# A change to a kernel

A Trainium2 kernel in raw Bass. Each change is traced through the code before it is run; then its result is given, and at the end why.

## The inputs

From the reference program:

~~~python
D_MODEL = 1024
BATCH = 1
SEQ = 256
DEPTH = 2
CHUNK = 64
EPS = 1e-6
N_A = DEPTH // 2
N_B = DEPTH - N_A
A_CHUNK = 128
A_DFF = 2 * D_MODEL
A_GROUPS = 8
A_GROUP_DIM = A_DFF // A_GROUPS
B_HEADS = 16
B_HEAD_DIM = D_MODEL // B_HEADS
N_LEFT_CHUNKS = 8
BAND = (N_LEFT_CHUNKS + 1) * CHUNK
MAX_REL = 256
ATTN_SCALE = B_HEAD_DIM ** -0.5
NEG_INF = -1e30
FFN_HIDDEN = -(-8 * D_MODEL // (3 * 256)) * 256
DEPTH_2 = 1
MEM_LEN = 256
HEAD_DIM = 64
NSA_HEADS = 8
NSA_KV_HEADS = 2
NSA_GROUP = NSA_HEADS // NSA_KV_HEADS
SB_HEADS = 8
MIX_WIDTH = (NSA_HEADS + SB_HEADS) * HEAD_DIM
CMP_LEN = 32
CMP_STRIDE = 16
CMP_HIDDEN = 256
SEL_BLOCK = 64
SEL_TOPK = 16
WINDOW = 512
Q_BLOCK = 128
ROT_DIM = HEAD_DIM // 4
ROPE_THETA = 500000.0
MEM_HEADS = 4
D_FF = 2816
NORM_EPS = 1e-6
NEG = -1e30
FORCE_SCORE = 1e4
KV_W = NSA_KV_HEADS * HEAD_DIM
IN_COLS = sum(IN_SPLITS)
_drawn_inputs = setup_inputs
def setup_inputs(seed=0):
    out = dict(first_inputs(seed))
    for name, value in second_inputs(seed + 1).items():
        if name != "x":
            out[name + "_2"] = value
    return out
def setup_inputs(seed=0):
    import zlib
    import numpy as np
    out = dict(_drawn_inputs(seed))
    spreads = {}
    factors = {'a_sgu_norm': 5.47,
     'kv_norm': 8.0,
     'b_norm': 8.0,
     'b_rel_bias': 5.303,
     'ffn_norm': 2.988,
     'nsa_q_norm_2': 8.0,
     'nsa_kc_norm_2': 8.0,
     'nsa_ks_norm_2': 8.0,
     'nsa_kw_norm_2': 8.0,
     'cmp_pos_k_2': 8.0,
     'cmp_pos_v_2': 3.128,
     'mem_x_norm_2': 8.0,
     'mem_kv_norm_2': 8.0,
     'mem_q_norm_2': 8.0,
     'mem_k_norm_2': 8.0,
     'ffn2_norm_2': 3.257}
    for name, (base, spread) in spreads.items():
        noise = np.random.default_rng([zlib.crc32(name.encode()), seed]).standard_normal(out[name].shape)
        drawn = base * np.exp(spread * noise) if base else spread * noise
        out[name] = __import__('jax').numpy.asarray(drawn.astype(out[name].dtype))
    for name, factor in factors.items():
        out[name] = (out[name] * factor).astype(out[name].dtype)
    return out
~~~

## The kernel

This version passes the check below. Parts that the changes do not touch are left out, as marked.

~~~python
from contextlib import ExitStack
import numpy as np
import concourse.bass as bass
from concourse import mybir
P = 128
F32 = mybir.dt.float32
F32R = mybir.dt.float32r
I32 = mybir.dt.int32
ALU = mybir.AluOpType
ACT = mybir.ActivationFunctionType
AX_X = mybir.AxisListType.X
TOK = 256
TT = TOK // P
D = 1024
KD = D // P
HEAD = 64
# ... lines 17 to 19 left out
A_DFF = 2048
A_GROUPS = 8
# ... lines 22 to 37 left out
BLK = 512
# ... lines 39 to 46 left out
Z_Q, Z_KC, Z_VC, Z_KS, Z_VS, Z_KW, Z_VW, Z_G, Z_SQ, Z_SK, Z_SV = (
# ... lines 48 to 54 left out
def build(nc, ins, out):
# ... lines 56 to 60 left out
        for c0 in list(range(start, n_cols, BLK)) + list(range(0, start, BLK)):
# ... lines 62 to 84 left out
    U_WOUT = by_rows(ins["a_w_out"], A_DFF)
    U_FFN = [ffn_units(ins["ffn_w_gate_up"][0], ins["ffn_w_gate_up"][0], FFN, ins["ffn_w_down"][0])]
# ... lines 87 to 98 left out
    U_MOUT = by_rows(ins["w_out_2"], D)
# ... lines 100 to 114 left out
    def banks(k):
        n_at[0] += k
        return n_at[0] - k
# ... lines 118 to 120 left out
    def ffn_numbers(with_memory=False):
        tr = splits(4)
# ... lines 123 to 137 left out
    def banks_list(n):
        return list(range(banks(n), n_at[0]))
    T_NORM_A = splits(4)
    C_WIN = blocks(8)
    MIX_ORDER = []
    for gp in range(5):
        if gp < 4:
# ... lines 145 to 150 stand in the diff
    C_WOUT = blocks(2)
    F = [ffn_numbers()]
# ... lines 153 to 155 left out
    N_KT = banks(4)
    C_Q = blocks(2)
    N_QT = banks(4)
# ... lines 159 to 164 left out
    F.append(ffn_numbers())
    T_MIX2 = splits(4)
# ... lines 167 to 175 stand in the diff
    N_SB += banks_list(2)
    N_CKT = banks(1)
    N_SB += banks_list(2)
    N_CS = banks(2)
    N_SB += banks_list(2)
    N_CP = banks(1)
    N_SB += banks_list(2)
    N_CO = banks(2)
    N_SB += banks_list(2)
# ... lines 185 to 194 stand in the diff
    C_MEMO = blocks(2)
    F.append(ffn_numbers())
    with ExitStack() as ctx:
        def sb(name, shape, dt=F32, where=ctx):
            return where.enter_context(nc.sbuf_tensor(name, shape, dt))
        def sem(name):
            return ctx.enter_context(nc.semaphore(name))
        acc = [ctx.enter_context(nc.psum_tensor(f"acc{i}", [P, BLK], F32)) for i in range(4)]
        tb = [ctx.enter_context(nc.psum_tensor(f"turn{i}", [P, BLK], F32)) for i in range(4)]
# ... lines 204 to 206 left out
        xt = [sb("xt0", [P, 2, KD, TOK], F32R)]
        with ExitStack() as s:
            xt.append(sb("xt1", [P, 2, KD, TOK], F32R, where=s))
        with ExitStack() as s:
            mqk = sb("mqk", [P, TT, 8, HEAD], where=s)
# ... lines 212 to 217 stand in the diff
        ident = sb("ident", [P, P])
        gain_rows = sb("gain_rows", [P, 2, D])
# ... lines 220 to 228 left out
        tiny = sb("tiny", [P, 1])
        mgain = sb("mgain", [P, 2, HEAD])
        with ExitStack() as s:
            uv = sb("uv", [P, TT, 2 * A_DFF], where=s)
            sgu_gain = sb("sgu_gain", [P, A_DFF], where=s)
            w_sp = sb("w_sp", [P, A_GROUPS, P], where=s)
            w_spr = sb("w_spr", [P, TT, A_GROUPS, P], where=s)
            b_sp = sb("b_sp", [P, A_GROUPS], where=s)
            vss = sb("vss", [P, TT, 4], where=s)
            mixed = sb("mixed", [P, BLK], where=s)
# ... lines 239 to 256 left out
        with ExitStack() as s:
            z = sb("z", [P, TT, IN_COLS], where=s)
            sqt = sb("sqt", [P, 4, TOK], where=s)
            skt = sb("skt", [P, 4, TOK], where=s)
# ... lines 261 to 282 left out
            mx2 = sb("mx2", [P, 12, 4], where=s)
            nm2 = sb("nm2", [P, 12, 4], where=s)
            sum2 = sb("sum2", [P, 2, TT, 8], where=s)
            rs2 = sb("rs2", [P, 2, TT, 8], where=s)
            with ExitStack() as s2:
                cmp_hl = [sb(f"cmp_{x}", [P, 2, 16, 32], F32R, where=s2) for x in ("high", "low")]
            pt2 = sb("pt2", [P, 2, BLK], where=s)
# ... lines 290 to 297 stand in the diff
            nm3 = sb("nm3", [P, 4, 4], where=s)
            sum3 = sb("sum3", [P, TT, 4], where=s)
            rs3 = sb("rs3", [P, TT, 4], where=s)
        nr = work[:, 0:1536].rearrange("p (t h d) -> p t h d", t=TT, d=HEAD)
# ... lines 302 to 305 left out
        sc_sw = work[:, 0:1536].rearrange("p (b n) -> p b n", b=3)
# ... lines 307 to 314 left out
        s_used = sem("weights_used")
# ... lines 316 to 318 left out
        s_read = sem("acc_read")
        s_turned = sem("bank_filled")
        s_thi = sem("turned_high")
        s_tfree = sem("bank_read")
# ... lines 323 to 329 left out
        s_spr = sem("spatial_scaled")
        s_prod = sem("mixed_ready")
# ... lines 332 to 346 left out
        s_hsq = sem("head_squares")
        s_hrs = sem("head_rstd")
# ... lines 349 to 351 left out
        s_chid = sem("cmp_hidden")
# ... lines 353 to 361 left out
        s_mq = sem("mem_q_ready")
        s_dch = sem("vector_chain")
        s_pch = sem("pool_chain")
        s_out = sem("stored")
# ... lines 366 to 372 stand in the diff
            return g if g <= G_FINAL else g - 1
        def xt_rows(buf, hl, t, q):
            return xt[buf][:, hl, 4 * q:4 * q + 4, t * P:(t + 1) * P]
        def pair(src, hl, k):
            first = src(hl, k)
            return bass.AP(first.tensor, first.offset, [list(first.ap[0]), [1, BLK]])
        def rev(ap, n):
            return bass.AP(ap.tensor, ap.offset + n - 1, [list(x) for x in ap.ap[:-1]] + [[-1, n]])
        def spread(ap, dims):
            return bass.AP(ap.tensor, ap.offset, [list(ap.ap[0])] + dims)
# ... lines 383 to 393 left out
        ITEMS_SW = ITEMS2 + items_of(4, which=1)
# ... lines 395 to 397 left out
        def _(sp):
            for t in range(TT):
                sp.dma_start(X[:, t, :], ins["x"][0, t * P:(t + 1) * P, :]).then_inc(s_x[t], 16)
            for u, (kt, n, parts) in enumerate(units):
# ... lines 402 to 404 left out
                for c0, src in parts:
                    w = src.ap[-1][1]
                    sp.dma_start(slot[:, :, c0:c0 + w], src).then_inc(s_loaded[u % RAW], 16)
            for t in range(TT):
                if t == 0:
                    sp.wait_ge(s_row, 8)
                else:
                    sp.wait_ge(s_read, F[3]["cd"] + 2)
# ... lines 413 to 415 left out
        def _(pool):
            chain = [0]
            def link(i):
                chain[0] += 1
                i.then_inc(s_pch, 1)
                pool.wait_ge(s_pch, chain[0])
# ... lines 422 to 446 left out
            def rsqrt_of(dst, src, n, width, ready, value, done):
                pool.wait_ge(ready, value)
                link(nc.gpsimd.tensor_scalar(src, src, 1.0 / width, EPS, ALU.mult, ALU.add))
                nc.gpsimd.tensor_tensor(dst, src, halfpow[0:src.shape[0], 0:n], ALU.pow).then_inc(done, 1)
                finished[done] = finished.get(done, 0) + 1
                pool.wait_ge(done, finished[done])
# ... lines 453 to 492 left out
            pool.wait_ge(s_read, F[0]["cd"] + 2)
# ... lines 494 to 502 left out
            pool.wait_ge(s_tfree, F[1]["norm"][0] + 4)
            pool.dma_start(xn[:], ins["mem_2"][0].rearrange("(t p) d -> p t d", p=P)).then_inc(s_meml, 16)
            for i, name in enumerate(("mem_q_norm_2", "mem_k_norm_2")):
                pool.dma_start(mgain[:, i], across(ins[name], HEAD)).then_inc(s_meml, 16)
# ... lines 507 to 513 left out
            pool.wait_ge(s_read, F[2]["cd"] + 2)
# ... lines 515 to 525 left out
            rsqrt_of(hrs[:, 0:24], hss[:, 0:24], 24, HEAD, s_hsq, 1, s_hrs)
            for i in range(6):
                if i == 2:
                    rsqrt_of(hrs[0:32, 24:25], hss[0:32, 24:25], 1, HEAD, s_hsq, 2, s_hrs)
                t, half, nk, js, _ = ITEMS2[i]
                a3 = sc2[:, i % 2, :].rearrange("p (h k) -> p h k", h=len(js))
                pool.wait_ge(s_sig, 2 * i + 1)
# ... lines 533 to 541 stand in the diff
            done = [0]
            def split_to(n):
                for u in range(done[0], min(n, N_UNITS)):
                    kt, w, _ = units[u]
                    act.wait_ge(s_loaded[u % RAW], arrived[u])
                    if u >= RING:
                        act.wait_ge(s_used, u - RING + 1)
                    nc.scalar.activation(w_hi[:, u % RING, 0:kt * w], raw[:, u % RAW, 0:kt * w],
                                         ACT.Copy).then_inc(s_hi, 1)
                done[0] = max(done[0], n)
# ... lines 552 to 558 left out
            def high(n, dst):
                act.wait_ge(s_turned, n + 1)
                src = tb[n % 4][:]
                if len(dst.shape) == 3:
                    src = src.rearrange("p (k n) -> p k n", k=dst.shape[1])
                nc.scalar.activation(dst, src, ACT.Copy).then_inc(s_thi, 1)
# ... lines 565 to 575 left out
            def ffn(f):
                u0, c0, tr = U_FFN[f][0], F[f]["c"], F[f]["tr"]
                for b in range(FFN_NB):
                    act.wait_ge(s_used, u0 + 2 * b + 2)
                    if b >= 2:
                        act.wait_ge(s_read, c0 + b - 1)
# ... lines 582 to 595 left out
            def softmax(items, k0, scores, negmax, sums, weights_at={}):
                for i, (t, half, nk, js, which) in enumerate(items):
                    if i in weights_at:
                        split_to(weights_at[i])
                    act.wait_ge(s_max, k0 + i + 1)
                    for e, j in enumerate(js):
                        seg = scores[:, i % scores.shape[1], e * nk:(e + 1) * nk]
                        last = nc.scalar.activation(seg, seg, ACT.Exp, bias=negmax[:, i, e:e + 1],
                                                    accum_out=sums(t, j, half, which))
                    last.then_inc(s_exp, 1)
# ... lines 606 to 608 left out
            split_to(1)
            high_rows(T_NORM_A, 0, 0)
# ... lines 611 to 616 stand in the diff
                    last = nc.scalar.activation(uv[:, t, (b + 4) % 8 * BLK:((b + 4) % 8 + 1) * BLK],
# ... lines 618 to 628 stand in the diff
            norm_stage(R_KV, 1, F[0]["cd"], T_KV, U_KV)
            for b in range(6):
# ... lines 631 to 635 left out
                act.wait_ge(s_used, u_done)
                if b >= 4:
                    act.wait_ge(s_turned, N_KT + 2 * (b - 4) + 2)
# ... lines 639 to 641 left out
                last.then_inc(s_read, 1)
# ... lines 643 to 665 left out
            for b in range(6):
                n = min(BLK, IN_COLS - b * BLK)
                act.wait_ge(s_used, U_MIN + 2 * b + 2)
# ... lines 669 to 671 left out
                last.then_inc(s_read, 1)
# ... lines 673 to 680 left out
            act.wait_ge(s_read, C_MIN + 6)
            nc.scalar.activation(gate[:], z[:, :, Z_G:Z_G + 24], ACT.Sigmoid).then_inc(s_gate, 1)
            act.wait_ge(s_turned, N_CHID + 1)
            nc.scalar.activation(hidg[:], tb[N_CHID % 4][0:32, :].rearrange("p (i m) -> p i m", i=2),
                                 ACT.Gelu_apprx_tanh).then_inc(s_chid, 1)
            split_to(U_MKV + 2)
            order = attention_order(6)
            for i in range(6):
                if i == 3:
                    act.wait_ge(s_used, U_MKV + 2)
                    for t in range(TT):
                        src = acc[2 * (C_MKV % 2) + t]
                        nc.scalar.activation(mqk[:, t, 4:8, :], src[:, 0:256].rearrange("p (h d) -> p h d", d=HEAD),
# ... lines 694 to 702 stand in the diff
                act.wait_ge(s_turned, n + 1)
                if i >= 2:
                    act.wait_ge(s_tfree, N_SB[order.index(("P", i - 2))] + 1)
                else:
# ... lines 707 to 713 stand in the diff
            norm_stage(R_MEMX, 5, C_MO, T_MX, U_MQ, (1, 1, 1))
            act.wait_ge(s_used, U_MQ + 1)
            for t in range(TT):
                last = nc.scalar.activation(mqk[:, t, 0:4, :], acc[2 * (C_MQ % 2) + t][:, 0:256].rearrange(
                    "p (h d) -> p h d", d=HEAD), ACT.Copy)
            last.then_inc(s_read, 1)
            split_to(U_MQ + 4)
            softmax(ITEMS3, K_MATT, sc3, nm3, lambda t, j, half, w: sum3[:, t, 2 * j + half:2 * j + half + 1])
# ... lines 722 to 725 left out
        def _(dve):
# ... lines 727 to 729 left out
            def link(i):
                chain[0] += 1
                i.then_inc(s_dch, 1)
                dve.wait_ge(s_dch, chain[0])
            def split_to(n):
                for u in range(done[0], min(n, N_UNITS)):
                    kt, w, _ = units[u]
                    dve.wait_ge(s_hi, u + 1)
                    V.tensor_tensor(w_lo[:, u % RING, 0:kt * w], raw[:, u % RAW, 0:kt * w],
                                    w_hi[:, u % RING, 0:kt * w].bitcast(F32), ALU.subtract).then_inc(s_lo, 1)
                done[0] = max(done[0], n)
            def low(n, m, dst, hi):
# ... lines 742 to 745 left out
                V.tensor_tensor(dst, src, hi.bitcast(F32), ALU.subtract).then_inc(s_tfree, 1)
            def low_pair(n, m, src, k):
                low(n, m, pair(src, 1, k), pair(src, 0, k))
# ... lines 749 to 785 left out
            def ffn(f):
                (u0, ud), c0 = U_FFN[f], F[f]["c"]
                tr = F[f]["tr"]
                for b in range(FFN_NB):
# ... lines 790 to 793 left out
                    last.then_inc(s_read, 1)
# ... lines 795 to 804 left out
            def copy_bank(n, dst, cols=BLK):
                dve.wait_ge(s_turned, n + 1)
                V.tensor_copy(dst, tb[n % 4][:, 0:cols]).then_inc(s_tfree, 1)
            def softmax(items, ns, k0, scores, bias, mx, negmax, pt, beside={}):
                n_buf = scores.shape[1]
                for n, (what, i) in zip(ns, attention_order(len(items), n_buf - 1)):
                    if what == "P" and i in beside:
                        beside[i]()
                    t, half, nk, js, _ = items[i]
                    nh = len(js)
                    if what == "S":
                        dve.wait_ge(s_turned, n + 1)
                        s3 = scores[:, i % n_buf, :].rearrange("p (h k) -> p h k", h=nh)
                        p3 = tb[n % 4][:].rearrange("p (h k) -> p h k", h=nh)
                        b = bias(items[i])
                        if b is None:
                            V.tensor_scalar(s3, p3, SCALE, None, ALU.mult).then_inc(s_tfree, 1)
                        else:
                            V.scalar_tensor_tensor(s3, p3, SCALE, b, ALU.mult, ALU.add).then_inc(s_tfree, 1)
                        dve.wait_ge(s_tfree, n + 1)
                        link(V.tensor_reduce(mx[:, i, 0:nh], s3, AX_X, ALU.max))
                        V.tensor_scalar(negmax[:, i, 0:nh], mx[:, i, 0:nh], -1.0, None, ALU.mult).then_inc(s_max, 1)
                    else:
                        if i >= 2:
                            dve.wait_ge(s_pv, k0 + i - 1)
                        copy_bank(n, pt[:, i % 2, :])
            for t in range(TT):
                scaled(X, R_A, G_A, t)
            split_to(1)
            low_rows(T_NORM_A, 0, 0)
# ... lines 835 to 840 stand in the diff
                    for t in range(TT):
                        seg = uv[:, t, A_DFF + b * BLK:A_DFF + (b + 1) * BLK]
                        link(V.tensor_tensor_reduce(mixed[:], seg, seg, 1.0, 0.0, ALU.mult, ALU.add,
                                                    vss[:, t, b:b + 1]))
# ... lines 845 to 872 stand in the diff
            norm_stage(1, F[0]["cd"], U_KV - 1, None, R_KV, G_KV, T_KV)
            for t in range(TT):
# ... lines 875 to 893 left out
            for half in range(2):
                for t in range(TT):
                    dst = xn[:, t, half * BLK:(half + 1) * BLK].rearrange("p (h d) -> p h d", d=HEAD)
                    V.tensor_tensor(dst, acc[2 * half + t][:].rearrange("p (h d) -> p h d", d=HEAD),
                                    spread(rs1[:, t, 8 * half:8 * half + 8], [[1, 8], [0, HEAD]]),
                                    ALU.mult).then_inc(s_o, 1)
# ... lines 900 to 936 left out
            for t in range(TT):
# ... lines 938 to 944 left out
                else:
                    r.then_inc(s_hsq, 1)
# ... lines 947 to 949 left out
            dve.wait_ge(s_tfree, N_CSEL + 1)
            for i in range(2):
                for g in range(2):
                    V.tensor_tensor(cmp_g[:, i, :, 16 * g:16 * g + N_CMP],
                                    spread(cmp_a[:, i, g, :], [[1, 16], [8, N_CMP]]),
                                    spread(pe_t[:, i, :], [[1, 16], [0, N_CMP]]), ALU.add).then_inc(s_cg, 1)
            split_to(U_MIN + 12)
            dve.wait_ge(s_hrs, 1)
            dve.wait_ge(s_trig, 2)
            link(V.tensor_copy(trig[:, :, :, 1, :], trig[:, :, :, 0, :]))
            for t in range(TT):
                for i, (h0, nh, c0) in enumerate(parts):
                    heads = nr[:, t, h0:h0 + nh, :]
# ... lines 963 to 975 left out
            def rope(x, t, nh, a, b, rows=P):
                x16 = x[:, :, 0:ROT]
                for y, i in ((a, 1), (b, 0)):
                    cs = spread(trig[0:rows, i, t, :, :], [[0, nh], [1, ROT]])
                    link(V.tensor_tensor(y, x16, cs, ALU.mult))
# ... lines 981 to 990 stand in the diff
                r = rope(nr[:, t], t, 12, rot_a, rot_b)
                if t == 0:
# ... lines 993 to 998 stand in the diff
                V.tensor_copy(dst, tb[(N_HEADS + i) % 4][:].rearrange("p (j t n) -> p j t n", j=2, t=2)
                              ).then_inc(s_tfree, 1)
            copy_bank(N_HEADS + 2, kkt[:].rearrange("p k n -> p (k n)"))
            dve.wait_ge(s_turned, N_CHT + 1)
            turned_hid = tb[N_CHT % 4]
            V.tensor_copy(hid[:].rearrange("p m n -> p (m n)"), turned_hid[:, 0:64])
            for m in range(2):
                for g in range(2):
                    last = V.tensor_copy(hidrep[:, m, g * 64:(g + 1) * 64].rearrange("p (j n) -> p j n", j=4),
# ... lines 1008 to 1013 stand in the diff
            def per_head(ap):
                return spread(ap, [[1, 8], [0, HEAD]])
# ... lines 1016 to 1019 left out
            def compressed_heads():
                n = N_CKV
                dve.wait_ge(s_turned, n + 1)
                V.tensor_copy(kcn[:, 2, :], tb[n % 4][0:32, 0:HEAD]).then_inc(s_tfree, 1)
                dve.wait_ge(s_tfree, n + 1)
                link(V.tensor_tensor(kcn[:, 0, :], kcn[:, 2, :], kcn[:, 2, :], ALU.mult))
                V.tensor_reduce(hss[0:32, 24:25], kcn[:, 0, :], AX_X, ALU.add).then_inc(s_hsq, 1)
                dve.wait_ge(s_turned, n + 2)
                V.tensor_tensor(vbd[:], spread(tb[(n + 1) % 4][:], [[0, 8], [1, HEAD]]),
                                spread(heads_of[:], [[1, 8], [0, HEAD]]), ALU.mult).then_inc(s_tfree, 1)
            def compressed_keys():
                dve.wait_ge(s_hrs, 2)
# ... lines 1032 to 1036 left out
            def compressed_scores():
                for g in range(2):
                    n = N_CS + g
                    dve.wait_ge(s_turned, n + 1)
                    V.tensor_tensor(shares[:, :, g],
                                    tb[n % 4][:, 0:P].rearrange("p (t j n) -> p t j n", t=2, j=4),
                                    spread(cmp_add[:], [[16, 2], [0, 4], [1, 16]]), ALU.add).then_inc(s_tfree, 1)
                dve.wait_ge(s_tfree, N_CS + 2)
                link(V.tensor_reduce(cmx[:], rows, AX_X, ALU.max))
                V.tensor_tensor(rows, rows, spread(cmx[:], [[1, 16], [0, 16]]), ALU.subtract).then_inc(s_cmx, 1)
            def compressed_shares():
                dve.wait_ge(s_cexp, 1)
                for g in range(2):
                    p4 = shares[:, :, g]
                    V.tensor_tensor(p4, p4, spread(cmp_keep[:], [[16, 2], [0, 4], [1, 16]]), ALU.mult).then_inc(s_cp, 1)
# ... lines 1052 to 1059 left out
            def compressed_out():
                for t in range(TT):
                    n = N_CO + t
                    dve.wait_ge(s_turned, n + 1)
                    V.tensor_tensor(o_heads(t, 0), heads3(tb[n % 4][:]), per_head(wgt[:, 0, t, :]), ALU.mult
                                    ).then_inc(s_tfree, 1)
            between = {2: compressed_heads, 4: compressed_keys, 6: compressed_scores, 8: compressed_shares,
                       10: compressed_out}
            order = attention_order(6)
# ... lines 1069 to 1078 stand in the diff
                c0 = P * (1 - t)
                if what == "S":
                    dve.wait_ge(s_sig, 2 * i + 2)
                    for e in range(nh):
                        seg = slice(e * nk, (e + 1) * nk)
                        r = V.tensor_tensor_scan(rev(scan2[:, i % 2, seg], nk), rev(sn2[:, i % 2, seg], nk),
                                                 rev(later[:, c0:c0 + nk], nk), 1.0, ALU.mult, ALU.max)
                        if e == 0:
                            r.then_inc(s_tfree, 1)
# ... lines 1088 to 1092 left out
                    V.tensor_tensor(a3[:, :, 0:nk - 1], a3[:, :, 0:nk - 1], s3[:, :, 1:nk], ALU.mult).then_inc(s_a, 1)
                else:
                    if i >= 2:
                        dve.wait_ge(s_sbpv, i - 1)
                    copy_bank(n, pt2[:, i % 2, :])
            dve.wait_ge(s_sbpv, 6)
            for t in range(TT):
                V.tensor_copy(o_heads(t, BLK), heads3(acc[t][:])).then_inc(s_sbo, 1)
# ... lines 1101 to 1106 stand in the diff
                                     ALU.mult))
                dve.wait_ge(s_pv, K_SW + 6 * (i + 1))
                for t in range(TT):
                    part_o = xn[:, t, i * BLK:(i + 1) * BLK]
                    link(V.tensor_tensor(heads3(part_o), heads3(acc[(2, 0)[i] + t][:]), per_head(wgt[:, i + 1, t, :]),
# ... lines 1112 to 1136 stand in the diff
            dve.wait_ge(s_pv, K_MATT + 4)
            for t in range(TT):
                V.tensor_tensor(xn[:, t, 0:256].rearrange("p (h d) -> p h d", d=HEAD),
                                acc[t][:, 0:256].rearrange("p (h d) -> p h d", d=HEAD),
                                spread(rs3[:, t, :], [[1, 4], [0, HEAD]]), ALU.mult).then_inc(s_o, 1)
            low_pair(T_MEMO[0], T_MEMO[1], xt_hl(0), 0)
# ... lines 1143 to 1147 left out
        def _(pe):
            mm = nc.tensor.matmul
            def take(n):
                if n >= 4:
                    pe.wait_ge(s_tfree, n - 3)
                return tb[n % 4]
            def turn(n, sources, before=None):
                b = take(n)
                for i, src in enumerate(sources):
                    last = nc.tensor.transpose(b[:, i * P:(i + 1) * P], src, ident[:])
                    if i == 0 and before:
                        last.then_inc(before, 1)
                last.then_inc(s_turned, 1)
# ... lines 1161 to 1170 left out
            def by_columns_unit(u, c, src, k0, last_k):
                kt, n, _ = units[u]
                if k0 == 0 and c >= 2:
                    pe.wait_ge(s_read, c - 1)
# ... lines 1175 to 1245 left out
            def ffn(f, g, tail):
                (u0, ud), c0 = U_FFN[f], F[f]["c"]
                tr = F[f]["tr"]
# ... lines 1249 to 1258 left out
                by_rows_all(ud, FFN_NB, F[f]["cd"], ht_hl, lambda i: pe.wait_ge(s_tfree, tr[i][0] + 1),
                            lambda: turn_hidden(FFN_NB - 1), tail)
            def attention(items, ns, k0, q, k, v, o, vready={}, between={}):
                waiting = []
                def values():
                    i, pos = waiting.pop(0)
                    t, half, nk, js, w = items[i]
                    pe.wait_ge(s_tfree, ns[pos] + 1)
# ... lines 1267 to 1274 left out
                def run(pt, scores, shares_ready, counted):
                    pts[:] = [pt, counted]
                    n_buf = scores.shape[1]
                    for pos, (what, i) in enumerate(attention_order(len(items), n_buf - 1)):
# ... lines 1279 to 1282 left out
                        if what == "S":
# ... lines 1284 to 1288 left out
                            last.then_inc(s_turned, 1)
                            if waiting:
                                values()
                        else:
# ... lines 1293 to 1297 left out
                            last.then_inc(s_turned, 1)
                            if waiting:
                                values()
                            waiting.append((i, pos))
                    values()
# ... lines 1303 to 1326 stand in the diff
            def turn_qk(n, b, c):
                pe.wait_ge(s_read, c + 1)
                for i in range(2):
                    turn(n + i, [qk[:, b, t, (2 * i + k) * P:(2 * i + k + 1) * P] for k in range(2) for t in range(TT)])
# ... lines 1331 to 1336 left out
            pe.wait_ge(s_tfree, T_Q[0] + 4)
# ... lines 1338 to 1343 left out
            pe.wait_ge(s_tfree, N_QT + 4)
# ... lines 1345 to 1353 left out
            by_rows_all(U_O, 4, C_O, xt_hl(0), tail=lambda: turn_rows(F[1]["norm"], G_FFN1, 0),
                        before_tile=lambda t: pe.wait_ge(s_tfree, T_O[0] + 2 * t + 2))
# ... lines 1356 to 1358 left out
            for b in range(2, 6):
                by_columns_block(U_MIN + 2 * b, C_MIN + b, xt_hl(0))
                if b == 2:
                    pe.wait_ge(s_read, C_MIN + 2)
                    bank = take(N_CSEL)
                    for i in range(2):
                        for g in range(2):
                            for odd in range(2):
                                for t in range(TT):
                                    c0 = (2 * i + g) * P + t * HEAD
# ... lines 1369 to 1371 left out
                    last.then_inc(s_turned, 1)
            pe.wait_ge(s_clo, 1)
            b = take(N_CHID)
            for i in range(2):
                for l in range(16):
# ... lines 1377 to 1379 left out
                    last = product(b[0:32, i * CMP_HID:(i + 1) * CMP_HID], [x[:, i, l, :] for x in cmp_hl],
                                   weights(u, l % 8, CMP_HID), l == 0, l == 15)
# ... lines 1382 to 1395 stand in the diff
                for m in range(2):
# ... lines 1397 to 1402 stand in the diff
                for k in range(KD):
                    for t in range(TT):
                        last = product(acc[2 * (C_MKV % 2) + t][:, i * 256:(i + 1) * 256],
                                       [xt[1][:, hl, k, t * P:(t + 1) * P] for hl in range(2)],
                                       weights(u, k, 256), k == 0, k == KD - 1)
                last.then_inc(s_used, 1)
            def compressed_heads():
                pe.wait_ge(s_tfree, N_CHT + 1)
# ... lines 1411 to 1413 left out
                last.then_inc(s_turned, 1)
# ... lines 1415 to 1417 left out
                last.then_inc(s_turned, 1)
                memory_product(0)
            def compressed_keys():
# ... lines 1421 to 1423 left out
                nc.tensor.transpose(b[:, 0:32], kcn[:, 0:2, :], ident[0:32, 0:32]).then_inc(s_turned, 1)
            def compressed_scores():
                pe.wait_ge(s_tfree, N_CKT + 1)
                for g in range(2):
                    b = take(N_CS + g)
                    rows = slice(64 * g, 64 * g + 64)
                    for t in range(TT):
                        for j in range(4):
                            c0 = 64 * t + 16 * j
                            last = mm(b[:, c0:c0 + 16], z[rows, t, j * P:(j + 1) * P], kct[rows, 16 * g:16 * g + 16],
                                      start=True, stop=True)
                    last.then_inc(s_turned, 1)
            def compressed_shares():
# ... lines 1437 to 1441 left out
                last.then_inc(s_turned, 1)
            def compressed_out():
                pe.wait_ge(s_tfree, N_CP + 1)
                for t in range(TT):
                    b = take(N_CO + t)
                    last = mm(b[:], cmp_st[:, t * P:(t + 1) * P], vbd[:].rearrange("p h d -> p (h d)"), start=True, stop=True)
                    last.then_inc(s_turned, 1)
            attention(ITEMS2, N_SB, 0,
                      lambda rows, j, t, half: sqt[rows, j, t * P:(t + 1) * P],
                      lambda rows, j, half, nk, w: skt[rows, j, 0:nk],
                      lambda kk, j, half, w: z[:, kk, Z_SV + (2 * j + half) * HEAD:Z_SV + (2 * j + half + 1) * HEAD],
                      lambda t, j, half, w: acc[t][:, (2 * j + half) * HEAD:(2 * j + half + 1) * HEAD],
                      between={2: compressed_heads, 4: compressed_keys, 6: compressed_scores, 8: compressed_shares,
                               10: compressed_out})(pt2, sc2, s_a, s_sbpv)
            attention(ITEMS_SW, N_SW, K_SW,
                      lambda rows, j, t, g: z[rows, t, j * P:(j + 1) * P],
                      lambda rows, j, g, nk, w: kkt[rows, w, 0:nk],
# ... lines 1459 to 1466 stand in the diff
                if t == 1:
                    turn_rows(T_MX, G_MEMX, 1)
                    pe.wait_ge(s_read, C_MO + 1)
                else:
                    pe.wait_ge(s_lo, U_MQ + 1)
                pe.wait_ge(s_tfree, T_MX[0] + 2 * t + 2)
                for k in range(KD):
                    last = product(acc[2 * (C_MQ % 2) + t][:, 0:256],
# ... lines 1475 to 1484 stand in the diff
                      lambda kk, j, half, w: mval[:, kk, (2 * j + half) * HEAD:(2 * j + half + 1) * HEAD],
                      lambda t, j, half, w: acc[t][:, (2 * j + half) * HEAD:(2 * j + half + 1) * HEAD],
                      )(pt3, sc3, s_exp, s_pv)
            pe.wait_ge(s_o, 10)
            turn(T_MEMO[0], [xn[:, t, k * P:(k + 1) * P] for k in range(2) for t in range(TT)])
            pe.wait_ge(s_tfree, T_MEMO[0] + 1)
# ... lines 1491 to 1520 left out
~~~

## The check

Each version is built for the chip and then run in the instruction-level simulator with its race detector on. The run must end, and the outputs must be finite and agree with the reference within bounds. A version can fail by a data race, a semaphore race, a deadlock, NaN or inf, wrong values, a read of memory that it has not written, or a refusal by the build. The simulator fills memory that was never written with NaN and refuses most reads of bytes that still belong to an earlier tile.

## Change 1, to the kernel above

~~~diff
--- before.py
+++ after.py
@@ -145,6 +145,7 @@
             MIX_ORDER += [("mix", gp, 0), ("mix", gp, 1)]
         if gp >= 1:
             MIX_ORDER += [("tr", gp - 1, 0), ("tr", gp - 1, 1)]
+    MIX_AT = {5: range(0, 2), 6: range(2, 6), 7: range(6, 16)}
     N_MIX = banks(16)
     M_MIX = m_at[0]
     m_at[0] += 8
@@ -167,9 +168,9 @@
     C_MIN = blocks(6)
     N_CSEL = banks(1)
     N_CHID = banks(1)
-    N_STQ = banks(4)
     N_HEADS = banks(3)
     N_CHT = banks(1)
+    N_STQ = banks(4)
     C_MKV = blocks(1)
     N_SB = banks_list(2)
     N_CKV = banks(2)
@@ -185,10 +186,11 @@
     N_SW = banks_list(24)
     K_SW = 12
     T_MO = splits(4)
+    N_MKT = banks(1)
     C_MO = blocks(2)
     T_MX = splits(4)
     C_MQ = blocks(1)
-    N_MQT = banks(2)
+    N_MQT = banks(1)
     N_MATT = banks_list(8)
     K_MATT = 24
     T_MEMO = splits(1)
@@ -212,6 +214,8 @@
             mval = sb("mval", [P, TT, 256], where=s)
             msq = sb("msq", [P, TT, 8, HEAD], where=s)
             mqt = sb("mqt", [P, 4, TOK], where=s)
+            mss = sb("mss", [P, 16], where=s)
+            mrs = sb("mrs", [P, 16], where=s)
         sb("under_xt1", [P, 2 * KD * TOK])
         X = sb("X", [P, TT, D])
         xn = sb("xn", [P, TT, D])
@@ -290,8 +294,6 @@
             vbd = sb("vbd", [P, 8, HEAD], where=s)
             hidg = sb("hidg", [32, 2, CMP_HID], where=s)
         with ExitStack() as s:
-            mss = sb("mss", [P, 16], where=s)
-            mrs = sb("mrs", [P, 16], where=s)
             sc3 = sb("sc3", [P, 2, BLK], where=s)
             pt3 = sb("pt3", [P, 2, BLK], where=s)
             mx3 = sb("mx3", [P, 4, 4], where=s)
@@ -366,7 +368,7 @@
         def xt_hl(buf):
             return lambda hl, k: xt[buf][:, hl, k, :]
         def uvt(hl, k):
-            return xt[k // KD][:, hl, k % KD, :]
+            return xt[1 - k // KD][:, hl, k % KD, :]
         def ht_hl(hl, k):
             return ht[:, hl, k, :]
         def norms_at(g):
@@ -533,9 +535,10 @@
                 nc.gpsimd.tensor_tensor(a3, a3, spread(earlier[:, P * (1 - t):P * (1 - t) + nk], [[0, len(js)], [1, nk]]),
                                         ALU.mult).then_inc(s_seen, 1)
                 pool.wait_ge(s_seen, i + 1)
+            rsqrt_of(mrs[:, 8:16], mss[:, 8:16], 8, HEAD, s_hsq, 3, s_hrs)
             row_rsqrts(2)
             load_gain(G_FFN3)
-            rsqrt_of(mrs[:], mss[:], 16, HEAD, s_hsq, 3, s_hrs)
+            rsqrt_of(mrs[:, 0:8], mss[:, 0:8], 8, HEAD, s_hsq, 4, s_hrs)
             row_rsqrts(2)
         @block.scalar
         def _(act):
@@ -611,6 +614,13 @@
             split_to(2)
             high_rows(T_NORM_A, 0, 1)
             split_to(RING)
+            def mix_steps(b):
+                for pos in MIX_AT.get(b, ()):
+                    what, gp, i = MIX_ORDER[pos]
+                    if pos in (10, 14):
+                        split_to(U_WOUT + (pos - 2) // 4 + 1)
+                    if what == "tr":
+                        high(N_MIX + pos, pair(uvt, 0, 4 * gp + 2 * i))
             for b in range(8):
                 act.wait_ge(s_used, U_WIN + 2 * b + 2)
                 for t in range(TT):
@@ -618,11 +628,7 @@
                                                 acc[2 * ((C_WIN + b) % 2) + t][:], ACT.Gelu)
                 last.then_inc(s_read, 1)
                 split_to(min(U_WIN + 2 * b + 6, U_WOUT + 2))
-            for pos, (what, gp, i) in enumerate(MIX_ORDER):
-                if pos in (4, 8):
-                    split_to(U_WOUT + 2 + pos // 4)
-                if what == "tr":
-                    high(N_MIX + pos, pair(uvt, 0, 4 * gp + 2 * i))
+                mix_steps(b)
             split_to(U_WOUT + 8)
             norm_stage(R_FFN0, 0, C_WOUT, F[0]["norm"], U_WOUT + 8)
             ffn(0)
@@ -694,9 +700,7 @@
                                              ACT.Copy)
                         last = nc.scalar.activation(mval[:, t, :], src[:, 256:512], ACT.Copy)
                     last.then_inc(s_read, 1)
-                    split_to(U_MOUT + 2)
                 if i == 4:
-                    split_to(U_MOUT + 4)
                     act.wait_ge(s_cmx, 1)
                     nc.scalar.activation(cmp_s, cmp_s, ACT.Exp, scale=SCALE).then_inc(s_cexp, 1)
                 n = N_SB[order.index(("S", i))]
@@ -707,7 +711,8 @@
                     act.wait_ge(s_tfree, N_HEADS + 3)
                 nc.scalar.activation(sc2[:, i % 2], tb[n % 4][:], ACT.Sigmoid, scale=SCALE).then_inc(s_sig, 1)
                 nc.scalar.activation(sn2[:, i % 2], tb[n % 4][:], ACT.Sigmoid, scale=-SCALE).then_inc(s_sig, 1)
-            softmax(ITEMS_SW, K_SW, sc_sw, nm2, lambda t, j, g, w: sum2[:, w, t, 4 * g + j:4 * g + j + 1])
+            softmax(ITEMS_SW, K_SW, sc_sw, nm2, lambda t, j, g, w: sum2[:, w, t, 4 * g + j:4 * g + j + 1],
+                    {i + 1: U_MOUT + i for i in range(1, 5)})
             for t in range(TT):
                 high_rows(T_MO, 0, t)
             split_to(U_MOUT + 4)
@@ -835,6 +840,25 @@
             split_to(2)
             low_rows(T_NORM_A, 0, 1)
             split_to(RING)
+            def mix_steps(b):
+                for pos in MIX_AT.get(b, ()):
+                    what, gp, i = MIX_ORDER[pos]
+                    n = N_MIX + pos
+                    if pos in (10, 14):
+                        split_to(U_WOUT + (pos - 2) // 4 + 1)
+                    if what == "mix":
+                        dve.wait_ge(s_turned, n + 1)
+                        V.tensor_tensor(mixed[:], tb[n % 4][:], sgu_gain[:, gp * BLK:(gp + 1) * BLK],
+                                        ALU.mult).then_inc(s_tfree, 1)
+                        dve.wait_ge(s_tfree, n + 1)
+                        for g in range(2):
+                            us = uv[:, i, gp * BLK + g * 256:gp * BLK + (g + 1) * 256]
+                            last = V.scalar_tensor_tensor(us, mixed[:, g * 256:(g + 1) * 256],
+                                                          b_sp[:, 2 * gp + g:2 * gp + g + 1], us, ALU.add, ALU.mult)
+                        last.then_inc(s_prod, 1)
+                        dve.wait_ge(s_prod, 2 * gp + i + 1)
+                    else:
+                        low_pair(n, M_MIX + 2 * gp + i, uvt, 4 * gp + 2 * i)
             for b in range(8):
                 dve.wait_ge(s_read, C_WIN + b + 1)
                 if b < 4:
@@ -845,28 +869,12 @@
                 if b == 3:
                     V.tensor_reduce(ss[:, 15, :], vss[:], AX_X, ALU.add).then_inc(s_vstat, 1)
                 split_to(min(U_WIN + 2 * b + 6, U_WOUT + 2))
-                if b == 5:
+                if b == 4:
                     dve.wait_ge(s_built, 3)
                     dve.wait_ge(s_rstd, 3)
                     for t in range(TT):
                         V.tensor_scalar(w_spr[:, t], w_sp[:], rstd[:, 15, t:t + 1], None, ALU.mult).then_inc(s_spr, 1)
-            for pos, (what, gp, i) in enumerate(MIX_ORDER):
-                n = N_MIX + pos
-                if pos in (4, 8):
-                    split_to(U_WOUT + 2 + pos // 4)
-                if what == "mix":
-                    dve.wait_ge(s_turned, n + 1)
-                    V.tensor_tensor(mixed[:], tb[n % 4][:], sgu_gain[:, gp * BLK:(gp + 1) * BLK],
-                                    ALU.mult).then_inc(s_tfree, 1)
-                    dve.wait_ge(s_tfree, n + 1)
-                    for g in range(2):
-                        us = uv[:, i, gp * BLK + g * 256:gp * BLK + (g + 1) * 256]
-                        last = V.scalar_tensor_tensor(us, mixed[:, g * 256:(g + 1) * 256],
-                                                      b_sp[:, 2 * gp + g:2 * gp + g + 1], us, ALU.add, ALU.mult)
-                    last.then_inc(s_prod, 1)
-                    dve.wait_ge(s_prod, 2 * gp + i + 1)
-                else:
-                    low_pair(n, M_MIX + 2 * gp + i, uvt, 4 * gp + 2 * i)
+                mix_steps(b)
             split_to(U_WOUT + 8)
             norm_stage(0, C_WOUT, U_WOUT + 7, None, R_FFN0, G_FFN0, F[0]["norm"])
             ffn(0)
@@ -981,10 +989,6 @@
                 link(V.tensor_tensor(x[:, :, 0:8], a[:, :, 0:8], b[:, :, 8:16], ALU.subtract))
                 return V.tensor_tensor(x[:, :, 8:16], a[:, :, 8:16], b[:, :, 0:8], ALU.add)
             split_to(U_CMP + 4)
-            dve.wait_ge(s_chid, 1)
-            V.memset(tiny[:], 0.0).then_inc(s_tfree, 1)
-            for i in range(4):
-                copy_bank(N_STQ + i, (sqt, skt)[i // 2][:, 2 * (i % 2):2 * (i % 2) + 2, :].rearrange("p k n -> p (k n)"))
             rot_a = xn[:, 0, 0:192].rearrange("p (h d) -> p h d", d=ROT)
             rot_b = xn[:, 0, 192:384].rearrange("p (h d) -> p h d", d=ROT)
             for t in range(TT):
@@ -993,6 +997,8 @@
                     link(r)
                 else:
                     r.then_inc(s_hn, 1)
+            dve.wait_ge(s_chid, 1)
+            V.memset(tiny[:], 0.0).then_inc(s_tfree, 1)
             for i in range(2):
                 dve.wait_ge(s_turned, N_HEADS + i + 1)
                 dst = z[:, :, 2 * i * P:2 * (i + 1) * P].rearrange("p t (j n) -> p j t n", j=2)
@@ -1008,6 +1014,8 @@
                                          spread(turned_hid[:, 64 + 32 * m + 16 * g:64 + 32 * m + 16 * g + 16],
                                                 [[0, 4], [1, 16]]))
             last.then_inc(s_tfree, 1)
+            for i in range(4):
+                copy_bank(N_STQ + i, (sqt, skt)[i // 2][:, 2 * (i % 2):2 * (i % 2) + 2, :].rearrange("p k n -> p (k n)"))
             split_to(U_MKV + 2)
             def o_heads(t, c0):
                 return z[:, t, Z_SQ + c0:Z_SQ + c0 + BLK].rearrange("p (h d) -> p h d", d=HEAD)
@@ -1069,10 +1077,6 @@
             for pos, (what, i) in enumerate(order):
                 if pos in between:
                     between[pos]()
-                if pos == 5:
-                    split_to(U_MOUT + 2)
-                if pos == 7:
-                    split_to(U_MOUT + 4)
                 n = N_SB[pos]
                 t, half, nk, js, _ = ITEMS2[i]
                 nh = len(js)
@@ -1101,6 +1105,18 @@
             def causal_bias(item):
                 t, half, nk, js, _ = item
                 return spread(causal[:, P * (1 - t):P * (1 - t) + nk], [[0, len(js)], [1, nk]])
+            def norm_heads(i):
+                heads = mqk[:, :, 4 * i:4 * i + 4, :]
+                if i == 1:
+                    dve.wait_ge(s_read, C_MKV + 1)
+                link(V.tensor_tensor(msq[:, :, 4 * i:4 * i + 4, :], heads, heads, ALU.mult))
+                V.tensor_reduce(mss[:, 8 * i:8 * i + 8].rearrange("p (t h) -> p t h", t=TT),
+                                msq[:, :, 4 * i:4 * i + 4, :], AX_X, ALU.add).then_inc(s_hsq, 1)
+                dve.wait_ge(s_hrs, 4 - i)
+                link(V.tensor_tensor(heads, heads, spread(mrs[:, 8 * i:8 * i + 8], [[4, TT], [1, 4], [0, HEAD]]),
+                                     ALU.mult))
+                V.tensor_tensor(heads, heads, spread(mgain[:, i, :], [[0, TT], [0, 4], [1, HEAD]]), ALU.mult
+                                ).then_inc(s_mq, 1)
             def combine(i):
                 link(V.reciprocal(rs2[:, i], sum2[:, i]))
                 link(V.tensor_tensor(wgt[:, i + 1], spread(gate[:, 0, i + 1:i + 2], [[24, 2], [3, 8]]), rs2[:, i],
@@ -1112,25 +1128,18 @@
                                          ALU.mult))
                     V.tensor_tensor(o_heads(t, 0), o_heads(t, 0), heads3(part_o), ALU.add).then_inc(s_o, 1)
                 dve.wait_ge(s_o, 4 + 2 * (i + 1))
-            softmax(ITEMS_SW, N_SW, K_SW, sc_sw, causal_bias, mx2, nm2, pt2, {8: lambda: combine(0)})
+            softmax(ITEMS_SW, N_SW, K_SW, sc_sw, causal_bias, mx2, nm2, pt2,
+                    {2: lambda: split_to(U_MOUT + 1), 3: lambda: split_to(U_MOUT + 2), 4: lambda: split_to(U_MOUT + 3),
+                     5: lambda: split_to(U_MOUT + 4), 6: lambda: norm_heads(1), 8: lambda: combine(0)})
             combine(1)
             for t in range(TT):
                 low_rows(T_MO, 0, t)
+            copy_bank(N_MKT, mqt[:, 2:4, :].rearrange("p k n -> p (k n)"))
             split_to(U_MOUT + 4)
             norm_stage(5, C_MO, U_MOUT + 3, None, R_MEMX, G_MEMX, T_MX, (1, 1, 1))
             dve.wait_ge(s_read, C_MQ + 1)
-            all_heads = mqk[:].rearrange("p t h d -> p (t h) d")
-            link(V.tensor_tensor(msq[:].rearrange("p t h d -> p (t h) d"), all_heads, all_heads, ALU.mult))
-            V.tensor_reduce(mss[:], msq[:].rearrange("p t h d -> p (t h) d"), AX_X, ALU.add).then_inc(s_hsq, 1)
-            dve.wait_ge(s_hrs, 3)
-            link(V.tensor_tensor(all_heads, all_heads, spread(mrs[:], [[1, 16], [0, HEAD]]), ALU.mult))
-            for t in range(TT):
-                for i in range(2):
-                    heads = mqk[:, t, 4 * i:4 * i + 4, :]
-                    V.tensor_tensor(heads, heads, spread(mgain[:, i, :], [[0, 4], [1, HEAD]]), ALU.mult
-                                    ).then_inc(s_mq, 1)
-            for i in range(2):
-                copy_bank(N_MQT + i, mqt[:, 2 * i:2 * i + 2, :].rearrange("p k n -> p (k n)"))
+            norm_heads(0)
+            copy_bank(N_MQT, mqt[:, 0:2, :].rearrange("p k n -> p (k n)"))
             softmax(ITEMS3, N_MATT, K_MATT, sc3, lambda item: None, mx3, nm3, pt3,
                     {i: lambda i=i: split_to(U_MQ + 2 + i) for i in range(3)})
             link(V.reciprocal(rs3[:], sum3[:]))
@@ -1303,24 +1312,27 @@
                 pts = [None, None]
                 return run
             pe.wait_ge(s_built, 2)
+            def mix_steps(b):
+                for pos in MIX_AT.get(b, ()):
+                    what, gp, i = MIX_ORDER[pos]
+                    pe.wait_ge(s_spr, 2)
+                    n = N_MIX + pos
+                    if what == "mix":
+                        b = take(n)
+                        for g in (2 * gp, 2 * gp + 1):
+                            last = mm(b[:, (g % 2) * 256:(g % 2 + 1) * 256], w_spr[:, i, g, :],
+                                      uv[:, i, A_DFF + g * 256:A_DFF + (g + 1) * 256], start=True, stop=True)
+                        last.then_inc(s_turned, 1)
+                    else:
+                        pe.wait_ge(s_prod, 2 * gp + 2)
+                        ks = (4 * gp + 2 * i, 4 * gp + 2 * i + 1)
+                        turn(n, [uv[:, t, k * P:(k + 1) * P] for k in ks for t in range(TT)])
             for t in range(TT):
                 turn_rows(T_NORM_A, G_A, t)
             by_columns_start(U_WIN, C_WIN, xt_hl(0), T_NORM_A, None)
             for b in range(2, 8):
                 by_columns_block(U_WIN + 2 * b, C_WIN + b, xt_hl(0))
-            pe.wait_ge(s_spr, 2)
-            for pos, (what, gp, i) in enumerate(MIX_ORDER):
-                n = N_MIX + pos
-                if what == "mix":
-                    b = take(n)
-                    for g in (2 * gp, 2 * gp + 1):
-                        last = mm(b[:, (g % 2) * 256:(g % 2 + 1) * 256], w_spr[:, i, g, :],
-                                  uv[:, i, A_DFF + g * 256:A_DFF + (g + 1) * 256], start=True, stop=True)
-                    last.then_inc(s_turned, 1)
-                else:
-                    pe.wait_ge(s_prod, 2 * gp + 2)
-                    ks = (4 * gp + 2 * i, 4 * gp + 2 * i + 1)
-                    turn(n, [uv[:, t, k * P:(k + 1) * P] for k in ks for t in range(TT)])
+                mix_steps(b)
             pe.wait_ge(s_tfree, N_MIX + 16)
             by_rows_all(U_WOUT, 8, C_WOUT, uvt, tail=lambda: turn_rows(F[0]["norm"], G_FFN0, 0))
             ffn(0, G_FFN0, lambda: turn_rows(T_KV, G_KV, 0))
@@ -1382,14 +1394,10 @@
                     if l % 8 == 7 and (i, l) != (1, 15):
                         last.then_inc(s_used, 1)
             last.then_inc(s_turned, 1)
-            pe.wait_ge(s_read, C_MIN + 6)
-            for i in range(4):
-                c0 = (Z_SQ, Z_SK)[i // 2] + 2 * (i % 2) * P
-                turn(N_STQ + i, [z[:, t, c0 + k * P:c0 + (k + 1) * P] for k in range(2) for t in range(TT)],
-                     s_used if i == 0 else None)
             pe.wait_ge(s_hn, 1)
             for i in range(3):
-                turn(N_HEADS + i, [nr[:, t, h:h + 2, :] for h in (4 * i, 4 * i + 2) for t in range(TT)])
+                turn(N_HEADS + i, [nr[:, t, h:h + 2, :] for h in (4 * i, 4 * i + 2) for t in range(TT)],
+                     s_used if i == 0 else None)
             pe.wait_ge(s_chid, 1)
             b = take(N_CHT)
             for i in range(2):
@@ -1397,6 +1405,10 @@
                     last = nc.tensor.transpose(b[:, (2 * i + m) * 32:(2 * i + m + 1) * 32],
                                                hidg[:, i, m * P:(m + 1) * P], ident[0:32, 0:32])
             last.then_inc(s_turned, 1)
+            pe.wait_ge(s_read, C_MIN + 6)
+            for i in range(4):
+                c0 = (Z_SQ, Z_SK)[i // 2] + 2 * (i % 2) * P
+                turn(N_STQ + i, [z[:, t, c0 + k * P:c0 + (k + 1) * P] for k in range(2) for t in range(TT)])
             def memory_product(i):
                 u = U_MKV + i
                 pe.wait_ge(s_lo, u + 1)
@@ -1459,8 +1471,12 @@
                       lambda kk, j, g, w: z[:, kk, (Z_VS, Z_VW)[w] + g * HEAD:(Z_VS, Z_VW)[w] + (g + 1) * HEAD],
                       lambda t, j, g, w: acc[(2, 0)[w] + t][:, (4 * g + j) * HEAD:(4 * g + j + 1) * HEAD],
                       {0: (s_read, C_MKV + 1), 6: (s_sbo, 2)})(pt2, sc_sw, s_exp, s_pv)
+            def turn_heads(n, i):
+                pe.wait_ge(s_mq, 2 - i)
+                turn(n, [mqk[:, t, 4 * i + 2 * k:4 * i + 2 * k + 2, :] for k in range(2) for t in range(TT)])
             pe.wait_ge(s_o, 8)
             turn_out(T_MO, lambda t, k: z[:, t, Z_SQ + k * P:Z_SQ + (k + 1) * P])
+            turn_heads(N_MKT, 1)
             by_rows_all(U_MOUT, 4, C_MO, xt_hl(0), before_tile=lambda t: pe.wait_ge(s_tfree, T_MO[0] + 2 * t + 2),
                         tail=lambda: turn_rows(T_MX, G_MEMX, 0))
             for t in range(TT):
@@ -1475,10 +1491,8 @@
                                    [xt[0][:, hl, k, t * P:(t + 1) * P] for hl in range(2)],
                                    weights(U_MQ, k, 256), k == 0, k == KD - 1)
             last.then_inc(s_used, 1)
-            pe.wait_ge(s_mq, 4)
-            for i in range(2):
-                turn(N_MQT + i, [mqk[:, t, 4 * i + 2 * k:4 * i + 2 * k + 2, :] for k in range(2) for t in range(TT)])
-            pe.wait_ge(s_tfree, N_MQT + 2)
+            turn_heads(N_MQT, 0)
+            pe.wait_ge(s_tfree, N_MQT + 1)
             attention(ITEMS3, N_MATT, K_MATT,
                       lambda rows, j, t, half: mqt[rows, j, t * P:(t + 1) * P],
                       lambda rows, j, half, nk, w: mqt[rows, 2 + j, 0:nk],
~~~

### Trace

1. Hunks in order.
 - `MIX_AT` splits the 16 `MIX_ORDER` positions over blocks 5, 6 and 7.
 - `N_STQ` moves behind `N_HEADS` and `N_CHT`. `N_MKT` is added and `N_MQT` shrinks to 1.
 - `mss`, `mrs` move into the `xt1` overlay. `uvt` swaps the two `xt` buffers.
 - Pool: one 16-wide rsqrt becomes two 8-wide ones (`s_hsq` 3 and 4).
 - ACT: `mix_steps` runs inside the block loop; the `U_MOUT` splits move into the `ITEMS_SW` softmax.
 - DVE: `mix_steps`, `w_spr` at b 4, STQ copies after CHT, memset after rope, `norm_heads`, `N_MKT` copy.
 - PE: `mix_steps`, heads turned before CHT and STQ, `s_used` moved onto the first heads transpose, `turn_heads`.

2. Do the mixing steps read `uv` too early? ACT writes block `(b + 4) % 8`, so b 0..3 fill v and b 4..7 fill u blocks 0..3. `MIX_AT[5]` holds mix 0, needing u block 0 (b=4); DVE has passed `s_read >= C_WIN + 6`. `MIX_AT[6]` holds mix 1 and tr 0, needing u block 1 (b=5). `MIX_AT[7]` ends with mix 3, needing b=7, and DVE has passed `C_WIN + 8`. PE waits `s_spr` 2, which DVE raises in its b=4 trip, before any mix step. The inner `b = take(n)` rebinds b only after `MIX_AT.get(b, ())` was evaluated. Closed.

3. Does `uvt` overwrite the input of the WIN matmuls? k 0..7 now go to `xt[1]`, idle here. k 8..15 go to `xt[0]`, starting with tr 2 in `MIX_AT[7]`, which PE issues after block 7. The Trainium skill's TensorE page says matmuls start and complete in program order, so `s_turned` for tr 2 implies block 7 has finished reading `xt[0]`. Closed.

4. Does the overlay fit? `xt1` is 2·8·256·4 = 16384 bytes. `mqk` 4096, `mval` 2048, `msq` 4096, `mqt` 4096, `mss` and `mrs` 128 give 14464, and `under_xt1` reserves the place. `mss` is first written after `s_read >= C_MKV + 1`, which ACT raises after `s_used >= U_MKV + 2`, so the memory product has finished with `xt[1]`.

5. Do the head-norm counts match? `s_hsq`: 1 for the 24 heads, 2 in `compressed_heads`, 3 in `norm_heads(1)`, 4 in `norm_heads(0)`. Pool waits 3, then 4. DVE waits `s_hrs` `4 - i`: 3, then 4. `s_mq` reaches 1, then 2; `turn_heads` waits `2 - i`: 1, then 2. The operand `[[4, TT], [1, 4], [0, HEAD]]` matches `[P, 2, 4, 64]`. The square and the rstd product are linked before their readers. Pool reaches its third rsqrt after its six ITEMS2 trips, before DVE needs it at trip P 6. Closed.

6. `N_MKT` follows `T_MO` in numbering, on PE (`turn_out`, then `turn_heads(N_MKT, 1)`) and on DVE (`low_rows` twice, then `copy_bank`). The mqt copies complete before ITEMS3: PE waits `s_tfree >= N_MQT + 1`. The weight splits stay ordered: ACT splits `U_MOUT` before exp 2, and DVE takes that unit's low part before P 2, which follows exp 2. No cycle shows.

7. Now the reordered bank numbers. With a = `N_CHID`: heads are a+1..a+3, `N_CHT` = a+4, `N_STQ` = a+5..a+8, and `N_SB[0]` = a+9, since `C_MKV = blocks(1)` counts accumulator blocks. `N_CHT` waits `s_tfree >= a+1`, met by the memset on `tiny`, which depends on `s_chid` and follows rope; heads bank a+3 waits only a. The delayed `s_used` follows `s_hn`, and rope needs nothing from it on the printed lines. No deadlock.

8. What orders the STQ copies before their readers? DVE writes `sqt` from a+5 and a+6, and `skt` from a+7 and a+8:
 `copy_bank(N_STQ + i, (sqt, skt)[i // 2][:, 2 * (i % 2):...])`.
 The four copies are complete at `s_tfree` = a+9. The readers are the PE products of `attention(ITEMS2, N_SB, 0, ...)`, with `sqt[rows, j, ...]` and `skt[rows, j, 0:nk]`.

9. Which PE wait stands in between? After the last STQ turn come only function definitions, then the attention call. `take(n)` waits `s_tfree >= n - 3`. For `N_SB[0]` = a+9 that is a+6: only the first STQ copy, `sqt[:, 0:2]`. For `N_SB[1]` it is a+7, both `sqt` copies and no `skt`. The last STQ turn itself waits only `take(a+8)`, i.e. a+5.

10. How did the old order compare? There `N_STQ` was a+1..a+4, and `N_SB[0]` was also a+9. The wait at a+6 then exceeded a+5, the count after the fourth STQ copy. The slot wait alone carried this data dependency, and the move takes that away.

11. Could another wait close it? `memory_product(0)` waits `s_lo`, which DVE raises after the STQ copies, but it is called from `compressed_heads` at position 2, after the first score group. The explicit wait in `compressed_heads` is `N_CHT + 1` = a+5. `values()` waits `ns[pos] + 1`, later still. The other callers put explicit waits before their attention, such as `pe.wait_ge(s_tfree, N_MQT + 1)`; none stands before this one. The inside of the score branch is left out; it belongs to a function shared by all callers, and the printed parameters give it no `sqt`/`skt` count: `vready` is empty for this call.

12. Follow it: PE finishes turning a+8, sees `s_tfree` = a+6 after DVE's first STQ copy, and issues the products of S 0. DVE still has three copies to do, and both `skt` copies write bytes that those products read. Nothing orders them. In time, PE is probably early, so `skt` would hold older or unwritten bytes.

13. Weighing: the mixing, overlay, head-norm and `N_MKT` parts hold on the printed lines. The unordered access between DVE's `skt` (and later `sqt`) copies and PE's first score products exists on every schedule. The race detector should report it first; a refused read of unwritten bytes or wrong values is the alternative face of the same fault. The forecast is a data race on `skt`/`sqt`.

Verdict before the run: it fails with a data race (chance of passing: 9 in 100).

### Result

The version read memory that it had not written, or went out of bounds.

~~~text
RuntimeError: Attempt to read data for sbuf tensor skt (id: 57) accessed memory that's potentially conflicting with
  - ht (line 201, 
~~~

## Trying a fix

Steps 8 to 12 found it. The message names skt (id 57), still conflicting with the older ht, so PE read skt before DVE's copies. Line 201 belongs to ht's entry, where the message is cut. The first score bank waits a+6; the fourth copy supplies a+9, N_STQ + 4.

~~~diff
--- before.py
+++ after.py
@@ -1459,4 +1459,5 @@
                     last = mm(b[:], cmp_st[:, t * P:(t + 1) * P], vbd[:].rearrange("p h d -> p (h d)"), start=True, stop=True)
                     last.then_inc(s_turned, 1)
+            pe.wait_ge(s_tfree, N_STQ + 4)
             attention(ITEMS2, N_SB, 0,
                       lambda rows, j, t, half: sqt[rows, j, t * P:(t + 1) * P],
~~~

N_STQ + 4 is the count that the fourth STQ copy gives, so both sqt and skt are whole before S 0. All four STQ turns are already issued on PE, and DVE copies them before it waits for any score, so no cycle is added. No count or space changes. The remaining risk is a later fault, in the split head norms or the moved weight splits, which the stopped run hid. Chance of passing: 80 in 100.

The patched version passed the check.

The pass confirms that ordering S 0 behind all four STQ copies cures the fault, and that the second fault feared in the head norms or moved splits did not show; the patched version was not run on a chip. The whole reordering stays. PE gives up only starting S 0 while those copies run. By its name and its entries `vready` guards the values rather than the scores, so it is probably no other place for the wait; the lines that use it are left out.

## Why change 1 failed

The deciding rule is the check's own: the simulator refuses most reads of bytes that still belong to an earlier tile.

In the passing kernel `N_STQ` was a+1..a+4, with a = `N_CHID`, and its copies were complete at a+5. Two things covered them before the first score: `take(N_CHT)`, at a+8, already waited a+5, and `s_hn` followed the copies.

A chip could be harmed too: the Trainium skill's architecture page says engines run in parallel and synchronize only through semaphores, so the scores could use stale keys (not run).

The trace in hindsight. Steps 8 to 12 reach the cause. Step 13 went wrong: "The race detector should report it first". It ranked the missing order above the premature read without asking what the simulator does at that read. Step 12 already had PE "probably early"; the STQ `copy_bank` calls are the only printed writes to `skt`, and the first slot waits, a+6 and a+7, both fall short of a+8, the count after the first `skt` copy. A first read ahead of the first write under that name is the refused read.

Step 10 is too narrow: "The slot wait alone carried this data dependency", meaning the one at `N_SB[0]`. The old `take(N_CHT)` had the cover as well. A third cover is missed: PE's `pe.wait_ge(s_hn, 1)` stood before the heads, and DVE raised `s_hn` in rope, after the four copies in its in-order queue; the change moves the copies behind rope.

Two smaller slips leave the conclusion standing. Step 11 says "The other callers put explicit waits before their attention", but the `ITEMS_SW` call follows the `ITEMS2` call with none. Step 2 says `MIX_AT[7]` "ends with mix 3", but mix 3 is at positions 10 and 11, and positions 14 and 15 are tr 3.

To carry over. When bank numbers are reordered, recount for every consumer of a copied-out bank whether `take`'s n-3, or another wait before the consumer, still reaches the copy's count. If the uncovered read is the first under that name, expect the read check to be able to stop the run before a race is reported.
